# A change to a kernel

A Trainium2 kernel in raw Bass. Each change is traced through the code before it is run; then its result is given, and at the end why.

## The inputs

From the reference program:

~~~python
D_MODEL = 2048
BATCH = 1
SEQ = 256
DEPTH = 1
N_BRANCHES = 3
POOL_WINDOWS = (2, 4, 8, 16)
N_POOL_GROUPS = 4
POOL_DIM = D_MODEL // 2
POOL_GROUP_DIM = POOL_DIM // N_POOL_GROUPS
CONV_DIM = D_MODEL // 2
CONV_WIDTH = 3
N_HEADS = 8
HEAD_DIM = 128
N_KV_HEADS = 2
GROUP = N_HEADS // N_KV_HEADS
ATTN_DIM = N_HEADS * HEAD_DIM
IDX_HEADS = 16
IDX_DIM = 64
TOPK_MAX = 256
Q_BLOCK = 128
NUM_BUCKETS = 32
MAX_EXACT = NUM_BUCKETS // 2
MAX_DISTANCE = 128
BRANCH_DIM = D_MODEL // 2
MLP_HIDDEN = 4 * D_MODEL
NORM_EPS = 1e-6
IN_SPLITS = (POOL_DIM, CONV_DIM, CONV_DIM, CONV_DIM, ATTN_DIM, N_KV_HEADS * HEAD_DIM,
             N_KV_HEADS * HEAD_DIM, IDX_HEADS * IDX_DIM, IDX_DIM, IDX_HEADS)
IN_WIDTH = sum(IN_SPLITS)
CTX_LEN = 256
GRID_W = 64
ATT_W = (3 * D_MODEL) // 4
N_Q_HEADS = ATT_W // HEAD_DIM
N_KV_HEADS_2 = 4
Q_PER_KV = N_Q_HEADS // N_KV_HEADS_2
KV_W = N_KV_HEADS_2 * HEAD_DIM
FNET_W = D_MODEL // 4
N_FNET_GROUPS = 4
FNET_GROUP = FNET_W // N_FNET_GROUPS
def setup_inputs(seed=0):
    out = dict(first_inputs(seed))
    for name, value in second_inputs(seed + 1).items():
        if name != "x":
            out[name + "_2"] = value
    return out
def setup_inputs(seed=0):
    import zlib
    import numpy as np
    out = dict(_drawn_inputs(seed))
    spreads = {}
    factors = {'ctx_2': 5.758,
     'b_ada_2': 8.0,
     'norm_g_2': 8.0,
     'q_norm_g_2': 8.0,
     'k_norm_g_2': 8.0,
     'final_g_2': 5.563}
    for name, (base, spread) in spreads.items():
        noise = np.random.default_rng([zlib.crc32(name.encode()), seed]).standard_normal(out[name].shape)
        drawn = base * np.exp(spread * noise) if base else spread * noise
        out[name] = __import__('jax').numpy.asarray(drawn.astype(out[name].dtype))
    for name, factor in factors.items():
        out[name] = (out[name] * factor).astype(out[name].dtype)
    return out
~~~

## The kernel

This version passes the check below. Parts that the changes do not touch are left out, as marked.

~~~python
import math
from collections import defaultdict
from contextlib import ExitStack
import numpy as np
import concourse.bass as bass
from concourse import mybir
from concourse.alu_op_type import AluOpType as ALU
ACT = mybir.ActivationFunctionType
AX = mybir.AxisListType.X
F32 = mybir.dt.float32
F32R = mybir.dt.float32r
D = 2048
EPS = 1e-6
KC = 2
NRAW = 5
# ... lines 16 to 20 left out
TURN_QK = ((6, 7), (5, 7), (5, 7), (5, 7), (5, 4))
# ... lines 22 to 35 left out
    rs = np.tile(np.stack([-si, si], 2).reshape(256, 128), (1, 4))
    rc = rc.reshape(2, 128, 512).transpose(1, 0, 2).reshape(128, 1024)
    rs = rs.reshape(2, 128, 512).transpose(1, 0, 2).reshape(128, 1024)
# ... lines 39 to 43 left out
    f = {"k_ident": np.eye(128), "k_recip": np.tile(1.0 / np.arange(1, 17), (128, 1)), "k_onehot": onehot, "k_cm": cm, "k_rc": rc, "k_rs": rs,
         "k_cs": cs, "k_cd": cd}
# ... lines 46 to 56 left out
        self.sem, self.n = sem, 0
# ... lines 58 to 105 left out
def program(nc, a, out, scratch_e, scratch_x):
    ctx = ExitStack()
    with ctx:
        ctx.enter_context(nc.allow_low_precision("float32 values are kept in two exact float32r parts"))
        jobs = job_list(a)
        chunks, of, given = [], {}, [0, 0]
# ... lines 112 to 119 left out
        NQ = len(chunks)
# ... lines 121 to 127 stand in the diff
            ada_after[q].append(n)
# ... lines 129 to 136 left out
        pe_at, act_at, dve_at = defaultdict(list), defaultdict(list), defaultdict(list)
        def side(table, q, part, *arg):
            table[q].append((part, arg))
# ... lines 140 to 142 left out
        side(dve_at, 11, "vectors_b", 1)
        for tt in range(2):
            side(act_at, 8 + tt, "x0_square", tt)
            side(dve_at, 8 + tt, "x0_var", tt)
# ... lines 147 to 154 stand in the diff
        for u in range(2, 8):
            side(pe_at, u - 1, "turn_x", u)
        for u in range(3, 8):
            side(act_at, u - 2, "turn_x", u)
# ... lines 159 to 168 left out
        for tt in range(2):
# ... lines 170 to 196 left out
        side(pe_at, ada_at[63] + 2, "ada_fold")
        side(dve_at, ada_at[63] + 3, "ada_columns")
# ... lines 199 to 208 stand in the diff
            side(dve_at, q + 1, "row_norm", 2, tt)
            q = of["dn33"].end + 1 + tt
            side(dve_at, q, "mlp_add", tt)
            q = of["dn33"].end + 2 + tt
# ... lines 213 to 219 stand in the diff
                side(dve_at, q0 + i // n, "turn_x", 8 * s + i)
        for s, name in enumerate(("kc", "k", "qq0", "qq1", "qq2")):
            q = of[name].end
# ... lines 223 to 260 left out
        def at(name, shape, off, dt=F32):
            return nc.alloc_sbuf_tensor_at(name, shape, dt, offset=off)
        def sb(name, shape, dt=F32):
            size = 4 * int(np.prod(shape[1:]))
            t = at(name, shape, top[0], dt)
            top[0] += (size + 31) // 32 * 32
            return t
        raw = [sb(f"raw{i}", [128, KC, 512]) for i in range(NRAW)]
# ... lines 269 to 279 left out
        whi, wlo = split_buffers("whi", 64), split_buffers("wlo", 192)
        op0_at = line(64)
        op0h, op0l = sb("op0h", [128, 16, 256], F32R), sb("op0l", [128, 16, 256], F32R)
        op1_at = line(64)
        op1h, op1l = sb("op1h", [128, 16, 256], F32R), sb("op1l", [128, 16, 256], F32R)
        tmp_at = top[0]
        tmp = [sb(f"tmp{i}", [128, 512]) for i in range(6)]
        ident = sb("ident", [128, 128])
        vat = sb("vat", [128, 112])
        vbt = sb("vbt", [128, 114])
        csil = sb("csil", [128, 32])
        abt = sb("abt", [128, 32, 2])
        acol = sb("acol", [128, 16, 2])
        quad = sb("quad", [128, 4])
# ... lines 294 to 300 stand in the diff
        big = line(64)
        assert big + 72 * 1024 <= nc.sbuf_usable_end, (big, nc.sbuf_usable_end)
        def bg(name, shape, kb, dt=F32):
            return at(name, shape, big + int(kb * 1024), dt)
# ... lines 305 to 315 left out
        mx = bg("mx", [128, 16, 256], 28)
# ... lines 317 to 323 stand in the diff
        yah, yal = bg("yah", [128, 8, 256], 52, F32R), bg("yal", [128, 8, 256], 60, F32R)
# ... lines 325 to 328 left out
        foldm = bg("foldm", [128, 128], 71.5)
# ... lines 330 to 332 left out
        vc = bg("vc", [128, 2, 512], 4)
        X = bg("X", [128, 2, 2048], 8)
# ... lines 335 to 342 stand in the diff
        qtl = [op1l[:, 12:16, :], op1h[:, 12:16, :], qt[:, 0:4, :]]
        ktxl, ktch, ktcl = op1l[:, 8:12, :], op1h[:, 8:12, :], bg("ktcl", [128, 4, 256], 0, F32R)
# ... lines 345 to 357 left out
        X2 = bg("X2", [128, 2, 2048], 8)
        fgb = at("fgb", [128, 2048], op1_at)
        hi_of = {"xr": op1h, "x0": op0h, "x1": op0h, "x2": op0h, "pool": op1h, "conv": op1h, "mix": op1h, "hid0": op1h, "hid1": op1h, "hid2": op1h,
# ... lines 361 to 366 stand in the diff
            if name not in columns:
                columns[name] = used[0]
                used[0] += n
                assert used[0] <= 420
            return stat[:, columns[name]:columns[name] + n]
        bank = [ctx.enter_context(nc.psum_tensor(f"ps{i}", [128, 512], F32)) for i in range(8)]
        def pair_of(job):
            return bank[2 * job.pair], bank[2 * job.pair + 1]
        def turned_x0(u, j):
            if u == 0:
                return bank[4 + j][:, 0:256]
            return bank[4 + (u + 1) % 4][:, 256 * j:256 * j + 256]
        def half(ps):
            return ps[:, :].rearrange("p (k t) -> p k t", k=2)
        def sem(name):
            return ctx.enter_context(nc.semaphore("s_" + name))
        s_raw = [sem(f"raw{i}") for i in range(NRAW)]
        s_hi, s_lo, s_pe = sem("chunk_high"), sem("chunk_low"), sem("chunk_done")
        s_pair = [sem("pair0_read"), sem("pair1_read")]
        s_ada, s_adam, s_adav, s_a5 = sem("ada_block"), [sem("gate_summed0"), sem("gate_summed1")], sem("gate_added"), sem("gate_bias")
        s_adaq, s_adaf = sem("ada_quarters"), sem("ada_folded")
# ... lines 388 to 403 stand in the diff
        s_v1 = sem("v1")
        s_winr, s_pwm, s_psc, s_phi, s_plo = sem("pool_window"), sem("pool_weight"), sem("pool_scaled"), sem("pool_high"), sem("pool_operand")
        s_cy, s_chi, s_clo = sem("conv_taps"), sem("conv_high"), sem("conv_operand")
# ... lines 407 to 413 stand in the diff
        s_gained, s_dnsq, s_x2 = sem("gain_used"), sem("down_square"), sem("x2_rows")
# ... lines 415 to 424 left out
        s_mgv, s_mghi, s_mg = sem("mg_value"), sem("mg_high"), sem("mg_operand")
# ... lines 426 to 433 stand in the diff
        QK = ("kc", "k", "qq0", "qq1", "qq2")
# ... lines 435 to 448 stand in the diff
                                         ("norm_g_2", 16, "l (r c) -> (l r) c"), ("q_norm_g_2", 1, None), ("k_norm_g_2", 1, None),
                                         ("c_2", 16, "l (r c) -> (l r) c"), ("c_ctx_2", 16, "(r c) -> r c")):
                        sp.dma_start(vsu[r0:r0 + n, :], a[name] if pat is None else a[name].rearrange(pat, c=128)).then_inc(s_vb, 16)
                        r0 += n
                    sp.dma_start(vsu[82:114, :], a["b_ada_2"][:, 0:4096].rearrange("l (r c) -> (l r) c", c=128)).then_inc(s_vb, 16)
# ... lines 454 to 465 left out
                else:
                    j, k = m // 8, m % 8 * KC
                    wa = a["w_ada_2"][0].rearrange("(k p) n -> p k n", p=128)
                    sp.dma_start(raw[i % NRAW][:, :, :], wa[:, k:k + KC, 512 * j:512 * j + 512]).then_inc(s_raw[i % NRAW], 16)
            rows = out[0].rearrange("(t p) n -> p t n", p=128)
            for i, (tt, c0, c1) in enumerate(((0, 1536, 2048), (0, 0, 1536), (1, 1536, 2048), (1, 0, 768), (1, 768, 1536))):
                if i == 3:
# ... lines 473 to 481 stand in the diff
            landed[kind, m] = (i % NRAW, fills[i % NRAW])
        @block.gpsimd
        def _(pool):
            def rstd(name, tt):
                r = norm_no[name, tt]
                dst = norm_col(name, tt)[1]
                pool.wait_ge(s_var, r)
                pool.tensor_tensor(dst, dst, mhalf[:, 0:dst.shape[-1]], ALU.pow).then_inc(s_rstd, 1)
            def ada_sum(j):
                g = gbc[:, 512 * (j - 8):512 * (j - 7)]
                pool.wait_ge(s_ada, 8 * j + 8)
                pool.partition_all_reduce(tmp[4 + j % 2][:, :], tmp[4 + j % 2][:, :], 128, bass.bass_isa.ReduceOp.add).then_inc(s_adam[j % 2], 1)
                pool.wait_ge(s_a5, 32)
                pool.wait_ge(s_adam[j % 2], 1 + (j - 8) // 2)
                pool.tensor_tensor(g, g, tmp[4 + j % 2][:, :], ALU.add).then_inc(s_adav, 1)
            def peaks2(i):
                pool.wait_ge(s_max2, 2 * i + 2)
                pool.partition_all_reduce(peak[:, :, :], peak[:, :, :], 128, bass.bass_isa.ReduceOp.max).then_inc(s_peak2, 1)
# ... lines 500 to 508 stand in the diff
            pool.dma_start(oneh[0:32, :], a["k_onehot"]).then_inc(s_oneh, 16)
            pool.dma_start(cm[:, :, :], a["k_cm"].rearrange("p (t s) -> p t s", t=2)).then_inc(s_cm, 16)
            pool.dma_start(gqk[:, 0, :], a["q_norm_g_2"].partition_broadcast(128).rearrange("p a n -> p (a n)")).then_inc(s_gqk, 16)
# ... lines 512 to 523 stand in the diff
# ... lines 524 to 527 left out
            pool.wait_ge(s_ya, 8)
            pool.dma_start(g1b[:, :], a["norm_gains"][0, 1:2, :].partition_broadcast(128).rearrange("p a n -> p (a n)")).then_inc(s_g1b, 16)
            for i in range(4):
# ... lines 531 to 542 stand in the diff
            rstd("x1", 1)
            rstd("kc", 0)
            rstd("kc", 1)
            pool.wait_ge(s_acol, 1)
            for c in range(4):
# ... lines 548 to 551 left out
                src = a["norm_gains"][0, 3:4, 512 * c:512 * c + 512].partition_broadcast(128).rearrange("p a n -> p (a n)")
# ... lines 553 to 581 left out
            for i in range(2):
                pool.wait_ge(s_pe, of["ga1"].first + 4 + 4 * i)
# ... lines 584 to 588 left out
# ... lines 589 to 595 stand in the diff
            pool.wait_ge(s_pe, of["pa3"].end)
# ... lines 597 to 601 left out
        def _(pe):
            def turn_x0_part(kt, ps):
                for tt in range(2):
# ... lines 605 to 613 stand in the diff
                s, kp = u // 8, u % 8
# ... lines 615 to 629 stand in the diff
                    pe.wait_ge(s_qkr, 2)
                for i in range(4):
                    kt, tt = 2 * kp + i // 2, i % 2
                    mm = pe.transpose(ps[:, 128 * i:128 * i + 128], src[:, tt, 128 * kt:128 * kt + 128], ident[:, :])
                mm.then_inc(s_turn, 1)
            def x0_spread():
# ... lines 636 to 639 left out
            def vectors_b():
# ... lines 641 to 643 left out
                pe.transpose(bank[3][:, 128:242], vsu[0:114, :], ident[0:114, 0:114]).then_inc(s_vsu, 1)
            def bias_row():
                pe.wait_ge(s_oneh, 16)
# ... lines 647 to 652 stand in the diff
            def index_dots(u):
                tt, _, i = units[u]
                nh, nk = (2, 256) if tt else (4, 128)
                if u == 0:
                    pe.wait_ge(s_pair[of["qi0"].pair], of["qi0"].after)
                    pe.wait_ge(s_pair[of["qi1"].pair], of["qi1"].after)
                    pe.wait_ge(s_pair[of["kk"].pair], of["kk"].after)
# ... lines 660 to 669 left out
            def pool_weight(g):
# ... lines 671 to 761 left out
            def fourier_d(g):
# ... lines 763 to 765 left out
                for i in range(2):
# ... lines 767 to 773 stand in the diff
                if job.x in ("xr", "ctx", "x1", "x2"):
                    pe.wait_ge(s_oper, 8 * ("xr", "ctx", "x1", "x2").index(job.x) + k // 2 + 1)
                elif job.x == "x0":
                    pe.wait_ge(s_xnop, k // 2 + 1)
# ... lines 778 to 793 left out
            def chunk(q, tts=(0, 1), half=None):
# ... lines 795 to 806 left out
                for kk in range(KC):
# ... lines 808 to 811 left out
                    if job.mode == "T":
# ... lines 813 to 816 left out
                        for o, tt, c0, c1 in parts_of:
                            rows = slice(tt, 256, 2) if job.name == "ub" else slice(128 * tt, 128 * tt + 128)
# ... lines 819 to 832 left out
                elif 1 in tts:
                    mm.then_inc(s_pe, 1)
                elif q == NQ - 1:
                    mm.then_inc(s_o2first, 1)
            def warm(n):
# ... lines 838 to 849 stand in the diff
            for q in range(NQ - NSPL):
                for name, arg in pe_at[q]:
                    parts[name](*arg)
# ... lines 853 to 855 left out
            for half in range(2):
                for q in range(NQ - NSPL, NQ):
# ... lines 858 to 868 stand in the diff
                for j in range(2):
                    act.wait_ge(s_x[j], 16)
# ... lines 871 to 877 stand in the diff
                act.wait_ge(s_raw[i], v)
                if q >= NSPL:
                    act.wait_ge(s_pe, q - NSPL + 1)
# ... lines 881 to 891 stand in the diff
            def x2_square(tt):
                act.wait_ge(s_x2, tt + 1)
# ... lines 894 to 901 stand in the diff
            def turn_x(u):
                s, kp = u // 8, u % 8
                if s == 0:
# ... lines 905 to 910 stand in the diff
                if u == 8:
                    act.wait_ge(s_acol, 1)
                elif u == 24:
                    act.wait_ge(s_dnsq, 8)
                for j in range(2):
                    kt = 2 * kp + j
                    scale = (None, acol[:, kt, 1:2], vat[:, 32 + kt:33 + kt], acol[:, kt, 0:1])[s]
                    bias = (0.0, abt[:, kt, 1:2], 0.0, abt[:, kt, 0:1])[s]
                    i = act.activation(tm[:, 256 * j:256 * j + 256], ps[:, 256 * j:256 * j + 256], ACT.Identity, bias=bias, scale=scale)
                i.then_inc(s_turned, 1)
            def vectors_b():
                act.wait_ge(s_vbt, 1)
                act.activation(csil[:, :], vbt[:, 50:82], ACT.Sigmoid).then_inc(s_csig, 1)
            def index_relu(u):
# ... lines 925 to 928 left out
            def pool_scale(g):
# ... lines 930 to 932 left out
                for dt in range(2):
                    c = 2 * g + dt
                    act.activation(tmp[5][:, 256 * dt:256 * dt + 256], bank[7][:, 256 * dt:256 * dt + 256], ACT.Copy,
                                   scale=vbt[:, c:c + 1]).then_inc(s_psc, 1)
# ... lines 937 to 983 left out
            def fourier_t(g):
# ... lines 985 to 989 left out
                act.activation(tmp[4][:, :], bank[6][:, :], ACT.Copy).then_inc(s_ftr, 1)
# ... lines 991 to 997 stand in the diff
            def ep_copy(job, b0, b1):
                c = {"qi0": 0, "qi1": 4, "q0": 0, "q1": 4}[job.name]
                if job.name == "q0":
                    act.wait_ge(s_idx, 12)
                act.activation(qb[:, c:c + 2, :], half(b0), ACT.Copy).then_inc(s_pair[job.pair], 1)
# ... lines 1003 to 1128 left out
            def ep_o2(job, b0, b1):
                c = job.arg
                for tt in range(2):
                    if c == 3 and tt == 1:
                        for i in range(2):
                            act.wait_ge(s_o2v, 8 + i)
                            act.activation(tmp[3][:, 256 * i:256 * i + 256], X2[:, 1, 1536 + 256 * i:1792 + 256 * i], ACT.Square,
                                           accum_out=col("x3_halves")[:, i:i + 1]).then_inc(s_o2sq, 1)
                        break
                    act.wait_ge(s_o2v, 2 * c + tt + 1)
                    act.activation(tmp[2 * (c % 2) + tt][:, :], X2[:, tt, 512 * c:512 * c + 512], ACT.Square,
                                   accum_out=ss_all[:, 2, tt, c:c + 1]).then_inc(s_o2sq, 1)
                if c == 3:
                    act.wait_ge(s_rstd, norm_no["x3", 1])
                    act.wait_ge(s_o2g, 6)
                    x = X2[:, 1, 0:768]
                    act.activation(x, x, ACT.Copy, scale=norm_col("x3", 1)[1]).then_inc(s_fina, 1)
# ... lines 1146 to 1159 stand in the diff
                if q + AHEAD < NQ:
                    high(q + AHEAD)
                if q in ends and ends[q].ep in eps:
                    if q < NQ - 1:
                        act.wait_ge(s_pe, q + 1)
                    eps[ends[q].ep](ends[q], *pair_of(ends[q]))
        @block.vector
        def _(v):
# ... lines 1168 to 1170 left out
                v.tensor_tensor(wlo["W"][0][:, kk, :], raw[0][:, kk, :], whi["W"][0][:, kk, :].bitcast(F32), ALU.subtract).then_inc((s_lo0, s_lo)[kk], 1)
# ... lines 1172 to 1204 left out
                            summed[f] = own.n
# ... lines 1206 to 1227 stand in the diff
                if u == 8:
                    v.wait_ge(s_pe, of["b23"].end)
                v.wait_ge(s_turned, u - 7)
                v.tensor_copy(h, x).then_inc(own.sem, own.up())
                v.wait_ge(own.sem, own.n)
# ... lines 1233 to 1239 stand in the diff
                v.wait_ge(s_sumsq, tt + 1)
                v.tensor_scalar(rs, part, ss, 1.0 / D, ALU.add, ALU.mult).then_inc(s_var, 1)
            def x0_diagonal():
                v.wait_ge(s_rstd, 2)
                for tt in range(2):
                    op = v.tensor_scalar(diagonal[:, 128 * tt:128 * tt + 128], ident[:, :], norm_col("x0", tt)[1], None, ALU.mult)
# ... lines 1246 to 1250 left out
            def x0_spread():
                v.wait_ge(s_spread, 1)
# ... lines 1253 to 1264 stand in the diff
                    v.tensor_copy(vat[:, 64:112], bank[3][:, 256:304])
# ... lines 1266 to 1270 left out
            def bias_row():
                v.wait_ge(s_erow, 1)
                v.tensor_copy(erow[0:8, :], bank[4][0:8, 0:384]).then_inc(s_erow_v, 1)
            def index_sum(u):
                tt, par, i = units[u]
                nh, nk = (2, 256) if tt else (4, 128)
                s, first = sc[:, tt, 0:nk], u in (0, 8)
# ... lines 1278 to 1418 left out
                v.scalar_tensor_tensor(X[:, tt, :], macc[:, tt, :], norm_col("mixed", tt)[1], X[:, tt, :], ALU.mult, ALU.add).then_inc(s_x1, 1)
# ... lines 1420 to 1489 left out
            def fourier_d(g):
# ... lines 1491 to 1498 left out
                v.tensor_tensor(tmp[5][:, 0:128], bank[7][:, 0:128], tmp[5][:, 256:384], ALU.add).then_inc(own.sem, own.up())
                v.tensor_tensor(tmp[5][:, 128:256], bank[7][:, 0:128], tmp[5][:, 256:384], ALU.subtract).then_inc(own.sem, own.up())
                v.wait_ge(own.sem, own.n)
                v.tensor_tensor(tmp[5][:, 0:256], tmp[5][:, 0:256], zs[:, 12 + g, :], ALU.mult).then_inc(s_fv, 1)
                v.wait_ge(s_fhi, g + 1)
# ... lines 1504 to 1510 stand in the diff
                c = {"qi0": 2, "qi1": 6, "q0": 2, "q1": 6}[job.name]
                if job.name == "q0":
# ... lines 1513 to 1520 left out
                    v.tensor_scalar(wi[:, tt, :], b[:, 256:272], norm_col("x0", tt)[1], col("quarter_rstd")[:, tt:tt + 1], ALU.mult, ALU.mult).then_inc(s_pair[job.pair], 1)
# ... lines 1522 to 1567 left out
                        v.tensor_reduce(norm_col("mixed", tt)[0], ss_all[:, 0, tt, :], AX, ALU.add).then_inc(own.sem, own.up())
# ... lines 1569 to 1663 left out
            def ep_o2_last(job, b0, b1):
# ... lines 1665 to 1690 left out
                ss = col("x3_halves")
                pre, rs = norm_col("x3", 1)
# ... lines 1693 to 1699 left out
                v.wait_ge(s_rstd, norm_no["x3", 1])
                v.wait_ge(s_o2g, 9)
                v.tensor_scalar(X2[:, 1, 1536:2048], tmp[1][:, :], rs, None, ALU.mult).then_inc(s_fin, 1)
                v.tensor_scalar(X2[:, 1, 768:1536], X2[:, 1, 768:1536], rs, None, ALU.mult).then_inc(s_fin, 1)
            eps = {"copy": ep_copy, "kk": ep_kk, "vw": ep_vw, "cc": ep_cc, "cb": ep_cb, "br": ep_br, "wo": ep_wo, "up": ep_up, "dn": ep_dn, "qk": ep_qk,
                   "silu": ep_silu, "pb": ep_pb, "pa": ep_pa, "o2": ep_o2}
            v.memset(tmp[0][:, 0:256], 0.0).then_inc(s_zero, 1)
# ... lines 1707 to 1717 stand in the diff
                low(i)
            for q in range(NQ):
# ... lines 1720 to 1749 left out
~~~

## The check

Each version is built for the chip and then run in the instruction-level simulator with its race detector on. The run must end, and the outputs must be finite and agree with the reference within bounds. A version can fail by a data race, a semaphore race, a deadlock, NaN or inf, wrong values, a read of memory that it has not written, or a refusal by the build. The simulator fills memory that was never written with NaN and refuses most reads of bytes that still belong to an earlier tile.

## Change 1, to the kernel above

~~~diff
--- before.py
+++ after.py
@@ -121,7 +121,7 @@
         ends = {j.end - 1: j for j in jobs}
         ada_after = defaultdict(list)
         n = 0
-        for q in ([16, 19, 22] + list(range(of["pool0"].first, of["cc0"].first, 3)) + [of["cb0"].first + 2, of["cb1"].first + 2])[:13] + list(range(of["q0"].first + 2, NQ, 3))[:51]:
+        for q in ([14, 17] + list(range(of["pool0"].first, of["cc0"].first, 3))) + list(range(of["q0"].first + 2, NQ, 3))[:54]:
             ada_after[q].append(n)
             n += 1
         for q in list(range(of["ga1"].first + 3, NQ, 3))[:31] + [of["ga1"].first + 99]:
@@ -147,8 +147,7 @@
         side(dve_at, 10, "x0_diagonal")
         side(pe_at, 11, "x0_spread")
         side(dve_at, 11, "x0_spread")
-        for p in range(8):
-            q = 12 + 2 * p
+        for p, q in enumerate((12, 15, 18, 20, 22, 25, 27, 29)):
             side(dve_at, q, "x0_norm", p)
             side(act_at, q + 1, "x0_high", p)
             side(dve_at, q + 2, "x0_low", p)
@@ -199,10 +198,8 @@
         for tt in range(2):
             side(dve_at, of["wo3"].end + tt, "x1_add", tt)
         for tt in range(2):
-            q = of["wo0"].first + 3 + 2 * tt
-            side(act_at, q, "ctx_square", tt)
-            side(dve_at, q, "row_var", 1, tt)
-            side(dve_at, q + 1, "row_norm", 1, tt)
+            q = of["wo1"].first + 7 + tt
+            side(dve_at if tt else act_at, q, "ctx_norm", tt)
             q = of["wo3"].end + 1 + tt
             side(act_at, q, "x1_square", tt)
             side(dve_at, q, "row_var", 2, tt)
@@ -213,7 +210,16 @@
             side(act_at, q, "x2_square", tt)
             side(dve_at, q, "row_var", 3, tt)
             side(dve_at, q + 1, "row_norm", 3, tt)
-        for s, q0, n in ((1, of["wo0"].first + 9, 1), (2, of["kc"].first + 6, 2), (3, of["vc"].first + 7, 2)):
+        for i in range(4):
+            side(act_at, of["wo1"].first + 1 + i, "ctx_square", i)
+        side(pe_at, of["wo1"].first + 5, "ctx_sums")
+        side(dve_at, of["wo1"].first + 5, "ctx_var")
+        for i in range(8):
+            q = of["wo1"].first + 9 + i * 11 // 7
+            side(dve_at, q, "ctx_turn", i)
+            side(act_at, q + 1, "turn_x", 8 + i)
+            side(dve_at, q + 2, "turn_x", 8 + i)
+        for s, q0, n in ((2, of["kc"].first + 6, 2), (3, of["vc"].first + 7, 2)):
             for i in range(8):
                 side(pe_at, q0 + i // 4 * (4 // n), "turn_x", 8 * s + i)
                 side(act_at, q0 + i // n, "turn_x", 8 * s + i)
@@ -294,7 +300,7 @@
         a5 = tmp[5]
         spread, diagonal, ones = tmp[4][:, 0:256], tmp[4][:, 256:512], tmp[5][:, 128:256]
         gqk = sb("gqk", [128, 2, 128])
-        mhalf = sb("mhalf", [128, 4])
+        mhalf = sb("mhalf", [128, 8])
         recip = sb("recip", [128, 16])
         stat = sb("stat", [128, 420])
         ss_all = sb("ss_all", [128, 3, 2, 4])
@@ -317,7 +323,7 @@
         cu = bg("cu", [128, 4, 256], 32)
         pw = bg("pw", [128, 4, 2, 256], 36)
         junk0 = bg("junk0", [128, 2048], 14)
-        x0t = bg("x0t", [128, 16, 256], 24)
+        x0t_parts = [bg("x0ta", [128, 12, 256], 24), bg("x0tb", [128, 4, 256], 45)]
         cz = bg("cz", [128, 4, 258], 44)
         gt = [bg(f"gt{i}", [128, 4, 256], 44 + 4 * i) for i in range(2)]
         x0 = bg("x0", [128, 2, 2048], 52)
@@ -335,8 +341,8 @@
         macc = bg("macc", [128, 2, 2048], 24)
         hch, hcl = bg("hch", [128, 16, 256], 40, F32R), bg("hcl", [128, 16, 256], 56, F32R)
         g1b = bg("g1b", [128, 2048], 0)
-        ctxs = at("ctxs", [128, 2, 2048], op0_at)
-        ctxj = at("ctxj", [128, 2048], op0_at + 16384)
+        ctxs = at("ctxs", [128, 16, 8, 32], op0_at)
+        ctxt = at("ctxt", [128, 16, 256], op0_at + 16384)
         zs = bg("zs", [128, 16, 256], 8)
         qt = bg("qt", [128, 12, 256], 24, F32R)
         ktx = bg("ktx", [128, 4, 256], 36, F32R)
@@ -361,6 +367,8 @@
                  "hid3": op1h, "att": op1h, "four": op1h, "ya": yah, "ctx": hch, "mg": mgh}
         lo_of = {"xr": op1l, "x0": op0l, "x1": op0l, "x2": op0l, "pool": op1l, "conv": op1l, "mix": op1l, "hid0": op1l, "hid1": op1l, "hid2": op1l,
                  "hid3": op1l, "att": op1l, "four": op1l, "ya": yal, "ctx": hcl, "mg": mgl}
+        def x0t(k, n):
+            return x0t_parts[0][:, k:k + n, :] if k < 12 else x0t_parts[1][:, k - 12:k - 12 + n, :]
         columns = {}
         used = [0]
         def col(name, n=2):
@@ -388,16 +396,17 @@
         s_acol = sem("ada_columns")
         s_dve = sem("dve_step")
         s_const = sem("pool_constants")
-        s_x = [sem(f"x_columns{i}") for i in range(3)]
+        s_x = [sem(f"x_columns{i}") for i in range(4)]
+        s_raw0a = sem("raw0_first_row")
         s_va, s_vg, s_vb, s_ident = sem("vectors_a"), sem("gate_vectors"), sem("vectors_b"), sem("ident")
         s_vst, s_vat, s_vsu, s_vbt, s_csig, s_csil = sem("va_turned"), sem("vat"), sem("vb_turned"), sem("vbt"), sem("c_sigmoid"), sem("c_silu")
         s_cm, s_gqk, s_oneh, s_relb, s_pm, s_pw = sem("cm"), sem("gqk"), sem("oneh"), sem("rel_bias"), sem("recip"), sem("pw")
         s_sumsq, s_var, s_rstd, s_rows = sem("row_squares"), sem("variance"), sem("rstd"), sem("rows_normed")
         s_o2first = sem("o2_first_rows")
-        s_zero, s_turn0, s_x0s, s_x0hi, s_oper0, s_lo0 = (
-            sem("zeros"), sem("x0_turned"), sem("x0_gained"), sem("x0_high"), sem("x_operand_first"), sem("chunk_low_first"))
+        s_zero, s_turn0, s_x0s, s_x0h0, s_x0hi, s_oper0, s_lo0 = (
+            sem("zeros"), sem("x0_turned"), sem("x0_gained"), sem("x0_high_first"), sem("x0_high"), sem("x_operand_first"), sem("chunk_low_first"))
         s_ones, s_diag, s_spread, s_rb = sem("ones"), sem("x0_diagonal"), sem("x0_spread"), sem("x0_spread_read")
-        s_xn, s_xnhi, s_xnop, s_hi0, s_table = sem("x0_normed"), sem("x0_normed_high"), sem("x0_operand"), sem("chunk_high_first"), sem("table_loaded")
+        s_xn, s_xnhi, s_xnop, s_hi0 = sem("x0_normed"), sem("x0_normed_high"), sem("x0_operand"), sem("chunk_high_first")
         s_turn, s_turned, s_oper = sem("x_turned"), sem("x_scaled"), sem("x_operand")
         s_skew, s_erow, s_erow_v, s_erow_w, s_bt = sem("bias_copies"), sem("bias_row"), sem("bias_row_read"), sem("bias_row_stored"), sem("bias_table")
         s_idx, s_idxr, s_idxs, s_mk = sem("index_dots"), sem("index_relu"), sem("index_sum"), sem("mask")
@@ -407,7 +416,7 @@
         s_sc1, s_max1, s_exp1, s_p1, s_tr1, s_trr1, s_av1, s_yhi, s_ya = (
             sem("scores1"), sem("max1"), sem("exp1"), sem("prob1"), sem("prob1_turned"), sem("prob1_read"), sem("values1"), sem("ya_high"), sem("ya_operand"))
         s_brm, s_mixv, s_mixh, s_mix = sem("branch_summed"), sem("mix_value"), sem("mix_high"), sem("mix_operand")
-        s_ctxin, s_xr, s_g1b = [sem("ctx_rows0"), sem("ctx_rows1")], sem("x_again"), sem("g1b")
+        s_ctxin, s_ctxsum, s_ctxn, s_xr, s_g1b = sem("ctx_rows"), sem("ctx_sums"), sem("ctx_normed"), sem("x_again"), sem("g1b")
         s_wosq, s_x1 = sem("wout_square"), sem("x1_rows")
         s_hsq, s_hhi, s_hid = sem("hidden_square"), sem("hidden_high"), sem("hidden_operand")
         s_gain = [sem("gain0"), sem("gain1")]
@@ -426,8 +435,8 @@
         s_o2half = sem("o2_half_columns")
         s_fgb, s_o2v, s_o2sq, s_o2g, s_fin, s_fina = (
             sem("final_gain"), sem("x3_rows"), sem("x3_square"), sem("x3_gained"), sem("out_rows0"), sem("out_rows1"))
-        s_out = [sem(f"out{i}") for i in range(5)]
-        norms = [("x0", 0), ("x0", 1), ("ctx", 0), ("ctx", 1), ("mixed", 0), ("mixed", 1), ("x1", 0), ("x1", 1), ("kc", 0), ("kc", 1),
+        s_out = sem("out")
+        norms = [("x0", 0), ("x0", 1), ("ctx", 0), ("mixed", 0), ("mixed", 1), ("x1", 0), ("x1", 1), ("kc", 0), ("kc", 1),
                  ("mlp", 0), ("mlp", 1), ("x2", 0), ("x2", 1), ("k", 0), ("k", 1), ("qq0", 0), ("qq0", 1), ("qq1", 0), ("qq1", 1),
                  ("qq2", 0), ("qq2", 1), ("x3", 0), ("x3", 1)]
         norm_no = {v: i + 1 for i, v in enumerate(norms)}
@@ -435,14 +444,28 @@
         SILU = ("za0", "za1", "zb", "za2")
         ROWS = ("x0", "ctx", "x1", "x2")
         def norm_col(name, tt):
-            w = 4 if name in QK else 1
+            w = 8 if name == "ctx" else 4 if name in QK else 1
             c = col(f"n_{name}{tt}", 2 * w)
             return c[:, 0:w], c[:, w:2 * w]
         block = ctx.enter_context(nc.Block())
         @block.sync
         def _(sp):
+            x_columns = a["x"][0].rearrange("(t p) c -> p t c", p=128)
+            def columns_of_x(j):
+                sp.dma_start(x0[:, :, 512 * j:512 * j + 512], x_columns[:, :, 512 * j:512 * j + 512]).then_inc(s_x[j], 16)
+            def weight_row(kk, landed):
+                sp.dma_start(raw[0][:, kk, :], of["qi0"].w[:, kk, 5632:6144]).then_inc(landed, 16)
+            sp.dma_start(ident[:, :], a["k_ident"]).then_inc(s_ident, 16)
+            weight_row(0, s_raw0a)
+            columns_of_x(0)
+            weight_row(1, s_raw[0])
             for i, (kind, m) in enumerate(loads):
-                if i == 4:
+                if i == 0:
+                    continue
+                if i in (2, 4):
+                    columns_of_x(i // 2)
+                if i == 5:
+                    columns_of_x(3)
                     sp.dma_start(vst[64:112, :], a["b_gate"].rearrange("l g (r c) -> (l g r) c", c=128)).then_inc(s_vg, 16)
                     r0 = 0
                     for name, n, pat in (("pool_scale", 8, "l (r c) -> (l r) c"), ("conv_w", 24, "l k (r c) -> (l k r) c"),
@@ -473,9 +496,8 @@
                     sp.wait_ge(s_fina, 1)
                 else:
                     sp.wait_ge(s_fin, (1, 2, 3, 0, 4)[i])
-                sp.dma_start(rows[:, tt, c0:c1], X2[:, tt, c0:c1]).then_inc(s_out[i], 16)
-            for i in range(5):
-                sp.wait_ge(s_out[i], 16)
+                sp.dma_start(rows[:, tt, c0:c1], X2[:, tt, c0:c1]).then_inc(s_out, 16)
+            sp.wait_ge(s_out, 80)
         landed, fills = {}, [0] * NRAW
         for i, (kind, m) in enumerate(loads):
             fills[i % NRAW] += 16 * (len(chunks[m][0].cols) if kind == "w" else 1)
@@ -500,9 +522,6 @@
             def totals2(i):
                 pool.wait_ge(s_sum2, 2 * i + 2)
                 pool.partition_all_reduce(total[:, :, :], total[:, :, :], 128, bass.bass_isa.ReduceOp.add).then_inc(s_total2, 1)
-            x_columns = a["x"][0].rearrange("(t p) c -> p t c", p=128)
-            for j, (c0, c1) in enumerate(((0, 512), (512, 1280), (1280, 2048))):
-                pool.dma_start(x0[:, :, c0:c1], x_columns[:, :, c0:c1]).then_inc(s_x[j], 16)
             pool.memset(mhalf[:, :], -0.5).then_inc(s_const, 1)
             pool.wait_ge(s_const, 1)
             pool.wait_ge(s_raw[0], 16)
@@ -512,12 +531,11 @@
             pool.dma_start(gqk[:, 1, :], a["k_norm_g_2"].partition_broadcast(128).rearrange("p a n -> p (a n)")).then_inc(s_gqk, 16)
             pool.dma_start(recip[:, :], a["k_recip"]).then_inc(s_pm, 16)
             pool.dma_start(a5[0:32, 0:8], a["rel_bias"]).then_inc(s_relb, 16)
+            pool.dma_start(pw[:, :, :, :], a["pool_w"].rearrange("l g (c p) d -> p (l g) c d", p=128)).then_inc(s_pw, 16)
             pool.wait_ge(s_erow_v, 1)
             pool.dma_start(bass.AP(scratch_e.tensor, 8 * SKEW, [[384, 8], [1, 384]]), erow[0:8, :]).then_inc(s_erow_w, 16)
             rstd("x0", 0)
             rstd("x0", 1)
-            pool.wait_ge(s_xnop, 8)
-            pool.dma_start(pw[:, :, :, :], a["pool_w"].rearrange("l g (c p) d -> p (l g) c d", p=128)).then_inc(s_pw, 16)
             pool.wait_ge(s_pe, of["pool1"].first)
             pool.wait_ge(s_erow_w, 16)
             pool.dma_start(bass.AP(scratch_e.tensor, 0, [[SKEW, 8], [513, 128], [1, 384]]),
@@ -531,12 +549,12 @@
                 t, c = i // 2, 1024 * (i % 2)
                 pool.wait_ge(s_pe, of["g20"].first + 8 + 6 * i)
                 pool.dma_start(X[:, t, c:c + 1024], a["x"][0, 128 * t:128 * t + 128, c:c + 1024]).then_inc(s_xr, 16)
-            for i in range(4):
-                t, c = i // 2, 1024 * (i % 2)
-                pool.wait_ge(s_pe, of["g23"].end + 2 * i)
-                pool.dma_start(ctxs[:, t, c:c + 1024], a["ctx_2"][0, 128 * t:128 * t + 128, c:c + 1024]).then_inc(s_ctxin[t], 16)
+            ctx_parts = a["ctx_2"][0].rearrange("(b r) (k g c) -> g b r k c", r=32, g=4, c=32)
+            pool.wait_ge(s_pe, of["g23"].end)
+            for g in range(4):
+                for b in range(8):
+                    pool.dma_start(ctxs[32 * g:32 * g + 32, :, b, :], ctx_parts[g, b]).then_inc(s_ctxin, 16)
             rstd("ctx", 0)
-            rstd("ctx", 1)
             rstd("mixed", 0)
             rstd("mixed", 1)
             rstd("x1", 0)
@@ -589,7 +607,7 @@
             pool.wait_ge(s_xw, 16)
             for i in range(4):
                 t, c = i // 2, 1024 * (i % 2)
-                pool.wait_ge(s_pe, of["pa0"].first + 4 * i)
+                pool.wait_ge(s_pe, of["pa1"].first + 8 * i)
                 pool.dma_start(X2[:, t, c:c + 1024], scratch_x[128 * t:128 * t + 128, c:c + 1024]).then_inc(s_xr2, 16)
             ada_sum(9)
             ada_sum(10)
@@ -605,9 +623,10 @@
                     mm = pe.transpose(ps[:, 128 * tt:128 * tt + 128], x0[:, tt, 128 * kt:128 * kt + 128], ident[:, :])
                 mm.then_inc(s_turn0, 1)
             def turn_x0(u):
-                pe.wait_ge(s_x[(u + 1) // 3], 16)
+                pe.wait_ge(s_x[u // 2], 16)
                 if u >= 3:
-                    pe.wait_ge(s_x0s, 2 if u < 5 else u - 2)
+                    pe.wait_ge(s_x0s, 2 if u < 6 else u - 3)
+                    pe.wait_ge(s_oper, 1)
                 for j in range(2):
                     turn_x0_part(2 * u + j, turned_x0(u, j))
             def turn_x(u):
@@ -615,15 +634,12 @@
                 if s == 0:
                     turn_x0(u)
                     return
-                src = (None, ctxs, macc, macc)[s]
+                src = macc
                 ps = bank[4 + u % 4]
                 if kp == 0:
-                    pe.wait_ge(s_rows, 2 * s)
+                    pe.wait_ge(s_rows, 2 * s - 2)
                 if kp >= 4:
                     pe.wait_ge(s_turned, u - 11)
-                elif kp == 0 and s == 1:
-                    pe.wait_ge(s_ya, 8)
-                    pe.wait_ge(s_acol, 1)
                 elif s == 2:
                     pe.wait_ge(s_turned, u - 11)
                 elif kp == 0 and s == 3:
@@ -647,6 +663,10 @@
                 pe.wait_ge(s_relb, 16)
                 pe.wait_ge(s_oper, 8)
                 pe.matmul(bank[4][0:8, 0:384], a5[0:32, 0:8], oneh[0:32, :], start=True, stop=True).then_inc(s_erow, 1)
+            def ctx_sums():
+                pe.wait_ge(s_sumsq, 6)
+                pe.wait_ge(s_ya, 8)
+                pe.matmul(bank[5][:, 0:8], foldm[:, :], norm_col("ctx", 0)[0], start=True, stop=True).then_inc(s_ctxsum, 1)
             def ada_fold():
                 pe.wait_ge(s_adaq, 16)
                 pe.matmul(bank[6][:, 0:256], foldm[:, :], quart[:, :, :, :], start=True, stop=True).then_inc(s_adaf, 1)
@@ -767,7 +787,7 @@
                     x = tmp[4][:, :].rearrange("p (e c t) -> p e c t", e=2, c=2)[:, :, i, :]
                     mm = pe.matmul(bank[7][:, 0:256], cdt[:, i, :], x, start=i == 0, stop=i == 1)
                 mm.then_inc(s_fd, 1)
-            parts = {"turn_x": turn_x, "x0_spread": x0_spread, "vectors_b": vectors_b, "bias_row": bias_row, "ada_fold": ada_fold, "index_dots": index_dots, "pool_weight": pool_weight,
+            parts = {"turn_x": turn_x, "x0_spread": x0_spread, "vectors_b": vectors_b, "bias_row": bias_row, "ctx_sums": ctx_sums, "ada_fold": ada_fold, "index_dots": index_dots, "pool_weight": pool_weight,
                      "scores1": scores1, "turn1": turn1, "values1": values1, "turn_x": turn_x,
                      "turn_qk": turn_qk, "scores2": scores2, "values2": values2, "fourier_t": fourier_t, "fourier_d": fourier_d}
             def operand_wait(job, k):
@@ -838,12 +858,12 @@
                 for i in range(n):
                     pe.matmul(bank[3][:, 0:256], tmp[0][:, 0:128], tmp[0][:, 0:256], start=True, stop=True)
             pe.wait_ge(s_zero, 1)
-            warm(7)
+            warm(4)
             pe.wait_ge(s_ident, 16)
             pe.wait_ge(s_va, 16)
             pe.transpose(bank[2][:, 0:64], vst[0:64, :], ident[0:64, 0:64]).then_inc(s_vst, 1)
+            warm(5)
             turn_x(0)
-            warm(2)
             turn_x(1)
             warm(2)
             assert not any(pe_at[q] for q in range(NQ - NSPL, NQ))
@@ -858,11 +878,10 @@
                     chunk(q, (1,), half)
         @block.scalar
         def _(act):
-            act.dma_start(ident[:, :], a["k_ident"]).then_inc(s_ident, 16)
             act.dma_start(vst[0:64, :], a["norm_gains"].rearrange("l g (r c) -> (l g r) c", c=128)).then_inc(s_va, 16)
-            def high_first():
-                act.wait_ge(s_raw[0], 16)
-                act.activation(whi["W"][0][:, 1, :], raw[0][:, 1, :], ACT.Copy).then_inc(s_hi, 1)
+            def high_first(kk):
+                act.wait_ge((s_raw0a, s_raw[0])[kk], 16)
+                act.activation(whi["W"][0][:, kk, :], raw[0][:, kk, :], ACT.Copy).then_inc((s_hi0, s_hi)[kk], 1)
             def x0_square(tt):
                 if tt:
                     act.wait_ge(s_sumsq, 1)
@@ -871,7 +890,7 @@
                 act.activation(junk0[:, 0:1024], x0[:, tt, 0:1024], ACT.Square, accum_out=col("x0_parts")[:, tt:tt + 1]).then_inc(s_sumsq, 1)
             def x0_high(p):
                 act.wait_ge(s_xn, p + 1)
-                act.activation(op0h[:, 2 * p:2 * p + 2, :], x0t[:, 2 * p:2 * p + 2, :], ACT.Copy).then_inc(s_xnhi, 1)
+                act.activation(op0h[:, 2 * p:2 * p + 2, :], x0t(2 * p, 2), ACT.Copy).then_inc(s_xnhi, 1)
             def high(q):
                 job, k = chunks[q]
                 i, v = landed["w", q]
@@ -881,11 +900,18 @@
                 act.activation(whi[job.mode][q % NSPL][:, :, 0:job.n], raw[i][:, :, 0:job.n], ACT.Copy).then_inc(s_hi, 1)
             def square(src, junk, name, tt):
                 act.activation(junk, src[:, tt, :], ACT.Square, accum_out=norm_col(name, tt)[0]).then_inc(s_sumsq, 1)
-            def ctx_square(tt):
-                act.wait_ge(s_ctxin[tt], 32)
-                if tt:
-                    act.wait_ge(s_sumsq, 3)
-                square(ctxs, ctxj[:, :], "ctx", tt)
+            def ctx_norm(tt):
+                act.wait_ge(s_rstd, norm_no["ctx", 0])
+                for b in range(4 * tt, 4 * tt + 4):
+                    x = ctxs[:, :, b, :]
+                    op = act.activation(x, x, ACT.Copy, scale=norm_col("ctx", 0)[1][:, b:b + 1])
+                op.then_inc(s_ctxn, 1)
+            def ctx_square(i):
+                act.wait_ge(s_ctxin, 512)
+                for b in (2 * i, 2 * i + 1):
+                    junk = ctxt[:, 2 * b:2 * b + 2, :].rearrange("p k (b c) -> p (k b) c", c=32)
+                    op = act.activation(junk, ctxs[:, :, b, :], ACT.Square, accum_out=norm_col("ctx", 0)[0][:, b:b + 1])
+                op.then_inc(s_sumsq, 1)
             def x1_square(tt):
                 act.wait_ge(s_x1, tt + 1)
                 square(X, macc[:, tt, :], "x1", tt)
@@ -894,8 +920,11 @@
                 square(X, macc[:, tt, :], "x2", tt)
             def turn_x0_part(u, j):
                 kt = 2 * u + j
-                act.wait_ge(s_turn0, 2 * u + 2 if u else kt + 1)
-                return act.activation(x0t[:, kt, :], turned_x0(u, j), ACT.Identity, scale=vat[:, kt:kt + 1])
+                act.wait_ge(s_turn0, 2 * u + 2)
+                return act.activation(x0t(kt, 1), turned_x0(u, j), ACT.Identity, scale=vat[:, kt:kt + 1])
+            def first_high(j):
+                act.wait_ge(s_turn0, j + 1)
+                act.activation(op1h[:, j, :], turned_x0(0, j), ACT.Identity, scale=vat[:, j:j + 1]).then_inc(s_x0h0, 1)
             def turn_x0(u):
                 turn_x0_part(u, 0)
                 turn_x0_part(u, 1).then_inc(s_x0s, 1)
@@ -905,6 +934,8 @@
                     turn_x0(u)
                     return
                 ps, tm = bank[4 + u % 4], tmp[2 + u % 2]
+                if s == 1:
+                    ps = ctxt[:, 2 * kp:2 * kp + 2, :].rearrange("p k t -> p (k t)")
                 act.wait_ge(s_turn, u - 7)
                 if kp >= 2:
                     act.wait_ge(s_oper, u - 1)
@@ -991,7 +1022,7 @@
             def fourier_d(g):
                 act.wait_ge(s_fv, g + 1)
                 act.activation(op1h[:, 12 + g, :], tmp[5][:, 0:256], ACT.Copy).then_inc(s_fhi, 1)
-            parts = {"x0_square": x0_square, "x0_high": x0_high, "vectors_b": vectors_b, "ctx_square": ctx_square, "x1_square": x1_square, "x2_square": x2_square, "turn_x": turn_x, "index_relu": index_relu,
+            parts = {"x0_square": x0_square, "x0_high": x0_high, "vectors_b": vectors_b, "ctx_square": ctx_square, "ctx_norm": ctx_norm, "x1_square": x1_square, "x2_square": x2_square, "turn_x": turn_x, "index_relu": index_relu,
                      "pool_scale": pool_scale, "softmax1_exp": softmax1_exp,
                      "turn1": turn1, "values1": values1, "scale_qk": scale_qk, "turn_qk": turn_qk, "scores2": scores2, "softmax2_exp": softmax2_exp,
                      "values2": values2, "fourier_t": fourier_t, "fourier_d": fourier_d, "split_kc": split_kc}
@@ -1146,14 +1177,17 @@
             eps = {"copy": ep_copy, "vw": ep_vw, "pool": ep_pool, "cu": ep_cu, "cb": ep_cb, "gate": ep_gate, "br": ep_br,
                    "wo": ep_wo, "up": ep_up, "dn": ep_dn, "qk": ep_qk, "v": ep_v, "silu": ep_silu, "gate2": ep_gate2, "pa": ep_pa, "o2": ep_o2}
             act.wait_ge(s_zero, 1)
-            act.activation(col("table"), tmp[0][:, 0:2], ACT.Identity).then_inc(s_table, 1)
+            act.activation(col("table"), tmp[0][:, 0:2], ACT.Identity)
+            high_first(0)
             act.wait_ge(s_vat, 1)
-            turn_x0_part(0, 0).then_inc(s_x0s, 1)
-            turn_x0_part(0, 1).then_inc(s_x0s, 1)
-            high_first()
-            for i in range(1, 3):
-                turn_x(i)
-                high(i)
+            first_high(0)
+            first_high(1)
+            high_first(1)
+            turn_x(1)
+            high(1)
+            turn_x(0)
+            turn_x(2)
+            high(2)
             for q in range(NQ):
                 for name, arg in act_at[q]:
                     parts[name](*arg)
@@ -1206,22 +1240,41 @@
             def variance(name, tt, n):
                 ss, rs = norm_col(name, tt)
                 v.tensor_scalar(rs, ss, 1.0 / n, EPS, ALU.mult, ALU.add).then_inc(s_var, 1)
+            def ctx_var():
+                ss, rs = norm_col("ctx", 0)
+                v.wait_ge(s_ctxsum, 1)
+                v.tensor_scalar(rs, bank[5][:, 0:8], 1.0 / D, EPS, ALU.mult, ALU.add).then_inc(s_var, 1)
+            def ctx_norm(tt):
+                v.wait_ge(s_rstd, norm_no["ctx", 0])
+                for b in range(4 * tt, 4 * tt + 4):
+                    x = ctxs[:, :, b, :]
+                    op = v.tensor_scalar(x, x, norm_col("ctx", 0)[1][:, b:b + 1], None, ALU.mult)
+                op.then_inc(s_ctxn, 1)
+            def ctx_turn(i):
+                k = slice(2 * i, 2 * i + 2)
+                if i == 0:
+                    v.wait_ge(s_ctxn, 2)
+                v.transpose(ctxt[:, k, :].rearrange("p k t -> p (k t)"), ctxs[:, k, :, :].rearrange("p k b c -> p (k b c)")).then_inc(s_turn, 1)
             def row_var(s, tt):
-                v.wait_ge(s_sumsq, 2 * s + tt + 1)
+                v.wait_ge(s_sumsq, 2 * s + tt + 3)
                 variance(ROWS[s], tt, D)
             def row_norm(s, tt):
                 src, dst = ((x0, x0), (ctxs, ctxs), (X, macc), (X, macc))[s]
                 v.wait_ge(s_rstd, norm_no[ROWS[s], tt])
                 v.tensor_scalar(dst[:, tt, :], src[:, tt, :], norm_col(ROWS[s], tt)[1], None, ALU.mult).then_inc(s_rows, 1)
-            def split_x0(u, j, n):
-                k = slice(2 * u + j, 2 * u + j + n)
-                v.wait_ge(s_x0s, u + j + 1 if u == 0 else u + 2)
-                v.tensor_copy(op1h[:, k, :], x0t[:, k, :]).then_inc(s_x0hi, 1)
-                v.wait_ge(s_x0hi, u + j + 1 if u == 0 else u + 2)
-                return v.tensor_tensor(op1l[:, k, :], x0t[:, k, :], op1h[:, k, :].bitcast(F32), ALU.subtract)
+            def first_low(j):
+                v.wait_ge(s_x0h0, j + 1)
+                v.scalar_tensor_tensor(op1l[:, j, :], turned_x0(0, j), vat[:, j:j + 1], op1h[:, j, :].bitcast(F32),
+                                       ALU.mult, ALU.subtract).then_inc((s_oper0, s_oper)[j], 1)
+            def split_x0(u):
+                k = slice(2 * u, 2 * u + 2)
+                v.wait_ge(s_x0s, 1 if u == 1 else u + 1)
+                v.tensor_copy(op1h[:, k, :], x0t(2 * u, 2)).then_inc(s_x0hi, 1)
+                v.wait_ge(s_x0hi, u)
+                v.tensor_tensor(op1l[:, k, :], x0t(2 * u, 2), op1h[:, k, :].bitcast(F32), ALU.subtract).then_inc(s_oper, 1)
             def turn_x(u):
                 if u < 8:
-                    split_x0(u, 0, 2).then_inc(s_oper, 1)
+                    split_x0(u)
                     return
                 s, k = u // 8, 2 * (u % 8)
                 h, l, x = (op0h, hch)[s == 1][:, k:k + 2, :], (op0l, hcl)[s == 1][:, k:k + 2, :], half(tmp[2 + u % 2])
@@ -1233,7 +1286,7 @@
                 v.tensor_tensor(l, x, h.bitcast(F32), ALU.subtract).then_inc(s_oper, 1)
             def x0_var(tt):
                 part, (ss, rs), x = col("x0_parts")[:, tt:tt + 1], norm_col("x0", tt), x0[:, tt, 1024:2048]
-                for j in (1, 2):
+                for j in (2, 3):
                     v.wait_ge(s_x[j], 16)
                 v.tensor_tensor_reduce(junk0[:, 1024:2048], x, x, 1.0, D * EPS, ALU.mult, ALU.add, ss).then_inc(own.sem, own.up())
                 v.wait_ge(own.sem, own.n)
@@ -1253,12 +1306,12 @@
                 v.tensor_copy(spread, bank[6][:, 0:256]).then_inc(s_rb, 1)
                 v.wait_ge(s_rb, 1)
             def x0_norm(p):
-                x = x0t[:, 2 * p:2 * p + 2, :]
+                x = x0t(2 * p, 2)
                 v.tensor_tensor(x, x, spread.unsqueeze(1).broadcast_to([128, 2, 256]), ALU.mult).then_inc(s_xn, 1)
             def x0_low(p):
                 k = slice(2 * p, 2 * p + 2)
                 v.wait_ge(s_xnhi, p + 1)
-                v.tensor_tensor(op0l[:, k, :], x0t[:, k, :], op0h[:, k, :].bitcast(F32), ALU.subtract).then_inc(s_xnop, 1)
+                v.tensor_tensor(op0l[:, k, :], x0t(2 * p, 2), op0h[:, k, :].bitcast(F32), ALU.subtract).then_inc(s_xnop, 1)
             def vectors_b(step):
                 if step == 0:
                     v.wait_ge(s_vsu, 1)
@@ -1504,7 +1557,7 @@
                 v.tensor_tensor(op1l[:, 12 + g, :], tmp[5][:, 0:256], op1h[:, 12 + g, :].bitcast(F32), ALU.subtract).then_inc(s_four, 1)
             parts = {"x0_var": x0_var, "x0_diagonal": x0_diagonal, "x0_spread": x0_spread, "x0_norm": x0_norm, "x0_low": x0_low, "vectors_b": vectors_b, "bias_row": bias_row, "index_sum": index_sum, "top_rounds": top_rounds, "pool_window": pool_window, "pool_low": pool_low, "conv_taps": conv_taps,
                      "softmax1_max": softmax1_max, "softmax1_scale": softmax1_scale, "values1": values1, "fold_map": fold_map, "ada_quarters": ada_quarters,
-                     "ada_columns": ada_columns, "row_var": row_var, "row_norm": row_norm, "turn_x": turn_x, "x1_add": x1_add, "mlp_add": mlp_add,
+                     "ada_columns": ada_columns, "ctx_var": ctx_var, "ctx_norm": ctx_norm, "ctx_turn": ctx_turn, "row_var": row_var, "row_norm": row_norm, "turn_x": turn_x, "x1_add": x1_add, "mlp_add": mlp_add,
                      "turn_qk": turn_qk, "split_kc": split_kc, "rotate": rotate, "softmax2_max": softmax2_max, "softmax2_less": softmax2_less, "softmax2_sum": softmax2_sum,
                      "softmax2_share": softmax2_share, "values2": values2, "values2_low": values2_low, "fourier_d": fourier_d}
             def ep_copy(job, b0, b1):
@@ -1707,11 +1760,9 @@
             v.memset(ones, 1.0).then_inc(s_ones, 1)
             v.wait_ge(s_vst, 1)
             v.tensor_copy(vat[:, 0:64], bank[2][:, 0:64]).then_inc(s_vat, 1)
-            v.wait_ge(s_raw[0], 16)
-            v.tensor_copy(whi["W"][0][:, 0, :], raw[0][:, 0, :]).then_inc(s_hi0, 1)
             low_first(0)
-            split_x0(0, 0, 1).then_inc(s_oper0, 1)
-            split_x0(0, 1, 1).then_inc(s_oper, 1)
+            first_low(0)
+            first_low(1)
             low_first(1)
             for i in range(1, 3):
                 turn_x(i)
~~~

### Trace

1. The hunks, in order.
 - Ada positions: first list now 10 long, second cut at 54. x0_norm positions respaced.
 - Context path: `ctx_square`, `ctx_sums`, `ctx_var`, `ctx_norm`, `ctx_turn` replace row norm plus PE turns. It touches `ctxs`, `ctxt`, bank 5, `s_ctxin`, `s_ctxsum`, `s_ctxn`, `s_turn`.
 - `mhalf` 4 to 8 columns. `x0t` split at 24 and 45 KB. New norms list.
 - Sync queue: ident, two rows of raw[0], x in four blocks; `s_out` merged.
 - Pool: x loads removed, `pw` load earlier, scratch_x reload later.
 - PE: start order, bank waits. ACT/DVE: `first_high`, `first_low`, `split_x0`, shifted `s_sumsq` waits.

2. Ada count. Before, 3 + r + 2 had to fill 13, so r is at least 8. With r = 8 the new total is 2 + 8 + 54 = 64, the former 13 + 51. The 64th block moves from q0.first+152 to +161. ACT `turn_x(8)` moves to wo1.first+10 and still waits on `s_acol`. The other positions depend on left-out job lists.

3. First weight. `weight_row(0)` raises `s_raw0a`, `weight_row(1)` raises `s_raw[0]` to 16; `fills[0]` also counts 16 for a one-block chunk. Columns 5632:6144 are the first 512 of the indexer, whose offset is 1024·5+256+256 = 5632. ACT `high_first(0)` waits `s_raw0a`, then raises `s_hi0`; the visible `low_first` code reads both after that. Load 5 reuses raw[0]; its wait is left out.

4. x blocks. `turn_x0(u)` reads columns 256u to 256u+255, block u//2: u=0 block 0, u=3 block 1, u=7 block 3. `x0_square` waits 0 and 1 for columns 0:1024; `x0_var` waits 2 and 3 for the rest. All covered.

5. Counts of `s_x0s`. ACT issues `turn_x(1)`, `turn_x(0)`, `turn_x(2)`, then 3 to 7, giving 1, 2, 3, ..., 8. `split_x0(1)` waits 1, `split_x0(2)` waits 3, `split_x0(7)` waits 8. `s_x0hi` counts u after u splits. `s_oper` gets 1 from `first_low(1)` and 7 from splits, 8 in all. ACT's context wait `s_oper, u - 1` at u=10 asks 9, met by the first context split.

6. Are banks reused safely on PE? u=3 writes bank 4: readers `first_high(0)`, `first_low(0)`, `turn_x0(0)`. `s_x0s` 2 and `s_oper` 1 cover them, VectorE being a strict FIFO. u=4 writes bank 5, same waits. u=5 writes bank 6, read by `turn_x(1)`, inside the 2. u=6 waits 3 for bank 7; u=7 waits 4 for bank 4, read by `turn_x(3)`. Closed.

7. Do ACT and DVE read bank 4 or 5 together? `first_low(0)` waits `s_x0h0` 1, raised by `first_high(0)`, so those two are ordered. ACT `turn_x(0)` reads banks 4 and 5 again with only `s_turn0` 2, and nothing orders it against `first_low`. The Trainium skill's PSUM page counts read against read in one bank and quadrant as a collision. Between lie `high_first(1)`, `turn_x(1)` and `high(1)`, the latter waiting for another weight load, so the overlap in time is remote. No bytes change between these two readers. This stays a possible fault, not a certain one.

8. Is the start free of deadlock? ACT's `turn_x(2)` waits `s_turn0` 6, from PE before chunk 1. Chunk 0 needs the first operand rows and raw[0] halves, all made by ACT instructions earlier than `turn_x(2)` and DVE instructions that wait only on those. PE then reaches `turn_x(2)`. Closed.

9. Operands of the new first split. `scalar_tensor_tensor` has one PSUM tensor, one SBUF tensor and a [128,1] scalar: legal on VectorE. It computes x·gain minus the rounded high part, the same low part. `x0t(kt, 1)` has shape [128,1,256] against an input of [128,256]; both hold 256 elements per partition, in the same order. Whether the builder compares shapes is not printed.

10. Space. `x0ta` is 12 KB at 24 to 36, `x0tb` 4 KB at 45 to 49. `pw` at 36 to 44 no longer meets either, so dropping `s_xnop` 8 is explained. `cz` and `gt` overlap `x0tb`; their visible jobs are cc/cb and gates, later than q=31 where `x0_low(7)` runs. Pad writes of `cz` are left out. `mhalf` is 16 then 32 bytes, both padded to 32. `stat` gains 12 columns under a 420 limit whose present total is not printed.

11. Context load. Row 32b+r and column 128k+32g+c land at partition 32g+r, position [k,b,c]. There are 32 DMAs, 512 counts, awaited in full. Buffers are 16·8·32·4 = 16 KiB each, inside the 32 KiB of op0, free after `g23.end`.

12. Context sums. `ctx_square(i)` handles b = 2i, 2i+1; junk for b=7 is ctxt rows 14 and 15, shape [128,16,32]. Four increments bring `s_sumsq` from 2 to 6, as `ctx_sums` waits. x1 then waits 7 and 8, x2 9 and 10: 2s+tt+3 agrees. `foldm` is ready on PE because `ada_fold` precedes; its contents are left out, but folding quarters of 32 partitions is the same sum needed. Bank 5 is guarded by `s_ya` 8.

13. Context norm and turn. `ctx_var` is the third variance, `norm_no` 3; rstd uses eight mhalf columns. ACT scales b 0 to 3, DVE 4 to 7, and `s_ctxn` 2 needs both. The 32×32 blockwise DVE transpose puts feature 32g+c on partitions and token 32b+r in the row, exactly `ctxt[:, k, t]`.

14. `s_turn` now has two producers. DVE gives 1 to 8, finishing at wo1.first+20. PE's u=16 waits `s_rows` 2, from row_norm of x1 after wo3.end, later on DVE. So 9 cannot come early. Bank 5 for u=17 waits `s_turned` 6, after `ctx_var`; bank 6 for u=18 follows `s_acol` through ACT. `s_rows` waits 2 and 4 match four remaining norms. hcl's last 512 bytes cover foldm, but both matmuls precede that write.

15. Output: five DMAs share `s_out`, and the only wait is the full 80. The scratch reload moves to at most pa1.first+24, under the later `pa3.end` wait in program order if pa jobs have eight chunks; their lengths are left out.

16. Weighing. Nothing printed fails for certain. The riskiest access is ACT's second read of banks 4 and 5 beside `first_low` (step 7), kept apart by timing only. `s_oper, 1` closes the later PE overwrite. Second are the [128,1,256] output and the unseen stat total. The likeliest forecast is a pass.

Verdict before the run: it passes the check (chance of passing: 66 in 100).

### Result

The version failed with a data race.

~~~text
PsumBankConflict: PSUM bank conflict (core 0): Activation READ(ps4) and the earlier DVE READ(ps4) both use PSUM bank 4, partitions 0-31, and nothing orders them: the earlier instruction is DVE instruction #5 and engine Activation is only synchronized with DVE instructions through #3.
Prior Instruction I-22336 : DVE TensorScalarPtr wait:S[s_x0_high_first]>=1 out=[dt.float32r@op1l_73_set:[[4096, 128], [1, 256]]] in=[dt.float32@ps4_set:[[512, 128], [1, 256]], dt.float32@vat_81_set:[[112, 128], [1, 1]], dt.float32@op1h_72_set:[[4096, 128], [1, 256]]] op0=AluOpType.mult reverse0=False op1=AluOpType.subtract reverse1=False apply_transpose=False is_tensor_scalar_addr=False is_scalar_tensor_tensor=True is_tensor_tensor_scan=False negate_second_output=False  update:S[s_x_operand_first]++1
Current Instruction I-19026 : ACT Activation wait:S[s_x0_turned]>=2 out=[dt.float32@x0ta_109_set:[[3072, 128], [1, 256]]] in=[dt.float32@ps4_set:[[512, 128], [1, 256]], 0, dt.float32@vat_81_set:[[112, 128], [1, 1]], 0] func=ActivationFunctionType.Identity 
~~~

## Trying a fix

Step 7 found this: `turn_x0(0)`, waiting `s_turn0` 2, is the Activation read of ps4; `first_low(0)`, waiting `s_x0h0` 1, is DVE #5. Activation knows DVE only through #3. It needs `s_oper` 1, raised by `first_low(1)`, which covers bank 5 too.

~~~diff
--- before.py
+++ after.py
@@ -927,4 +927,6 @@
                 act.activation(op1h[:, j, :], turned_x0(0, j), ACT.Identity, scale=vat[:, j:j + 1]).then_inc(s_x0h0, 1)
             def turn_x0(u):
+                if u == 0:
+                    act.wait_ge(s_oper, 1)
                 turn_x0_part(u, 0)
                 turn_x0_part(u, 1).then_inc(s_x0s, 1)
~~~

`s_oper` 1 comes from `first_low(1)`, after `first_low(0)` on the same engine, so both VectorE reads precede both ScalarE reads. `first_low(1)` needs `first_high(1)`, which ScalarE issues earlier, so no cycle forms. No count or space changes. The remaining risk is a fault the first one hid: the context path, the `stat` total already passed by the build, or left-out waits around `cz`, `foldm` and raw[0]. A pass is more likely than not. Chance of passing: 72 in 100.

The patched version passed the check.

The run confirms the cause and the cure: with ScalarE held behind `first_low(1)`, the whole check passes, though not run on a chip. The context path and the unseen `stat` total passed too. The wait is slightly wider than bank 4 alone needs: the bank 4 read in `turn_x(0)` needs only `first_low(0)`, but now waits for `first_low(1)` as well, which the bank 5 read needs. No other printed place shows the same slip.

## Why change 1 failed

The deciding rule is in the message and on the Trainium skill's PSUM page: two engines may not access one PSUM bank and quadrant at once, and a read against a read counts. A semaphore chain must therefore join the two readers. `s_turn0` comes from PE and orders each reader behind the writer, not behind the other reader.

Before the change ACT alone read banks 4 and 5 at this point, and `split_x0` read `x0t` in SBUF.

The same page reports `PSUM_COLLISION` and wrong data where a ScalarE read overlaps a VectorE read. A chip could go wrong if these reads overlap, which the work between them makes unlikely.

The trace in hindsight. Step 7 found the exact pair and then dismissed it. It noted that "nothing orders it against `first_low`", yet called the fault "possible" because "the overlap in time is remote". The check judges ordering, not elapsed time, so the missing wait was a certain failure. "No bytes change between these two readers" was beside the point, since the cited page counts reads against reads.

Listing ACT's waits before `turn_x(0)` would have settled it: `s_zero` and `s_vat` are the only DVE semaphores printed there, and both are raised before `first_low(0)`.

Step 16 repeated the error with "kept apart by timing only", then forecast a pass. Step 6 saw that PE needed `s_oper` 1 before overwriting these banks, but the same wait was not demanded of ACT. The patched version supplies it.

Step 12 took `ada_fold` before `ctx_sums` as given, while step 2 said positions depend on left-out lists. The doubts of steps 9 and 10 about the shape and the `stat` total did not matter: the failing version was already built and running when the message came.

To carry over. When a change adds a second engine's read of a PSUM bank in the same quadrant, find a semaphore chain between the two readers, in either direction, even if neither writes. Intervening work or a shared wait on the producer is not such a chain.
